# A change to a kernel

A Trainium2 kernel in raw Bass. Each change is traced through the code before it is run; then its result is given, and at the end why.

## The inputs

From the reference program:

~~~python
D_MODEL = 1024
BATCH = 1
SEQ = 512
DEPTH = 1
D_FF = 2816
A_WIDTH = 512
A_GROUPS = 8
A_GROUP_DIM = A_WIDTH // A_GROUPS
CHUNK = 128
B_HEADS = 8
B_QK_DIM = 64
B_V_DIM = 2 * B_QK_DIM
B_WIDTH = B_HEADS * B_V_DIM
ROPE_THETA = 500000.0
ROT_DIM = B_QK_DIM // 4
Q_BLOCK = 128
NORM_EPS = 1e-6
LN_EPS = 1e-5
COL_SIZES = (D_MODEL, D_MODEL, 2 * A_WIDTH,
             B_HEADS * 2 * B_QK_DIM, B_HEADS * 2 * B_QK_DIM, B_WIDTH)
IN_COLS = sum(COL_SIZES)
COL_SPLITS = tuple(int(c) for c in np.cumsum(COL_SIZES)[:-1])
_first_inputs = first_inputs
_narrow_inputs = first_inputs
D_SSM = 512
SSM_GROUP = 16
N_SSM_GROUPS = D_SSM // SSM_GROUP
SSM_STATE = 64
D_ATTN = D_MODEL - D_SSM
HEAD_DIM = 64
N_Q_HEADS = D_ATTN // HEAD_DIM
N_KV_HEADS = 2
Q_PER_KV = N_Q_HEADS // N_KV_HEADS
KV_DIM = N_KV_HEADS * HEAD_DIM
D_IN = D_SSM + D_ATTN + 2 * KV_DIM
WINDOW = 128
BLOCK = 128
N_BUCKETS = 32
MAX_DISTANCE = 128
CONV_WIDTH = 3
N_MOD = 6
EPS = 1e-6
NEG_INF = -1e30
def setup_inputs(seed=0):
    out = dict(first_inputs(seed))
    for name, value in second_inputs(seed + 1).items():
        if name != "x":
            out[name + "_2"] = value
    return out
def setup_inputs(seed=0):
    import zlib
    import numpy as np
    out = dict(_drawn_inputs(seed))
    spreads = {}
    factors = {'a_ln_gain': 4.415,
     'a_ln_bias': 4.485,
     'b_lambda_q1': 53.12,
     'norm1_w_2': 4.799,
     'lam_re_2': 64.0,
     'lam_im_2': 38.496,
     'log_dt_2': 45.56,
     'ssm_b_re_2': 48.976,
     'ssm_b_im_2': 52.64,
     'ssm_c_re_2': 53.52,
     'ssm_c_im_2': 51.296,
     'b_glu_2': 8.0,
     'q_norm_w_2': 8.0,
     'k_norm_w_2': 8.0,
     'sinks_2': 189.535,
     'out_norm_ssm_2': 6.604,
     'out_norm_attn_2': 6.439,
     'norm2_w_2': 4.353,
     'conv_b_2': 8.0}
    for name, (base, spread) in spreads.items():
        noise = np.random.default_rng([zlib.crc32(name.encode()), seed]).standard_normal(out[name].shape)
        drawn = base * np.exp(spread * noise) if base else spread * noise
        out[name] = jnp.asarray(drawn.astype(out[name].dtype))
    for name, factor in factors.items():
        out[name] = (out[name] * factor).astype(out[name].dtype)
    return out
~~~

## The kernel

This version passes the check below. Parts that the changes do not touch are left out, as marked.

~~~python
import itertools
import math
from contextlib import ExitStack
import numpy as np
import concourse.bass as bass
from concourse import mybir
F32 = mybir.dt.float32
F32R = mybir.dt.float32r
BF16 = mybir.dt.bfloat16
I32 = mybir.dt.int32
ALU = mybir.AluOpType
ACT = mybir.ActivationFunctionType
AX = mybir.AxisListType
P = 128
T = 512
# ... lines 16 to 28 left out
NS = 16
SG = 16
# ... lines 31 to 44 left out
CHUNK = 8
NC = T // CHUNK
NPOW = CHUNK + 1
QUAD = NS // 4
# ... lines 49 to 89 left out
        self.engine, self.semaphore, self.n = engine, semaphore, 0
# ... lines 91 to 94 left out
def build(nc, inp, rel_onehot, out):
    def col_major(w):
        return w.rearrange("l (k p) n -> p (l k) n", p=P)
    rot_dram = nc.dram_tensor("rotations", (P, 2, NS * NC), F32).ap()
    wb_dram = nc.dram_tensor("chunk_inputs", (P, NS, 2, 2, P // 2), F32).ap()
    ca_dram = nc.dram_tensor("chunk_outputs", (P, NS, 2, P), F32).ap()
    kernels_dram = nc.dram_tensor("chunk_kernels_in_rows", (P, NS, 2, P), F32).ap()
    tz_dram = nc.dram_tensor("chunk_kernels", (SG, NS, 2, CHUNK * SHIFT), F32).ap()
    band_dram = nc.dram_tensor("band", (NQ, P, BAND), F32)
    with ExitStack() as ctx:
# ... lines 105 to 107 left out
        def S(name):
            if name not in sems:
                sems[name] = ctx.enter_context(nc.semaphore(name))
            return sems[name]
# ... lines 112 to 158 left out
        h_hi, h_lo, tz, ca_out = overlay(
            2 * KD,
            (0, "h_hi", [P, KD, T], F32R), (KD, "h_lo", [P, KD, T], F32R),
            (0, "tz", [P, NS, 2, P], F32), (KD, "ca_out", [P, NS, 2, P], F32),
        )
        sb("h_area", [P, 2 * KD * T])
        (hid_hi, hid_lo, x_in, rows, oh, rel, gain_row, band, zero, bb, rot_ti, cc, powers, b_in, powers_back, c_in, angles8, wb_out,
         ca, wb_in, g_out, sines8, mod_acc, mod_raw) = overlay(
            2 * KF,
            (0, "hid_hi", [P, KF, T], F32R), (KF, "hid_lo", [P, KF, T], F32R),
            (0, "x_in", [P, TB, D], F32), (8, "rows", [P, 3, P], F32), (9, "oh", [33, BAND], F32),
            (10, "rel", [33, NQ], F32), (11, "gain_row", [2 * KD, P], F32), (BESIDE + 3, "band_row", [NQ, BAND], F32),
            (BESIDE, "zero", [P, ZEROS], F32),
            (BESIDE, "bb", [P, 2, NS, SG], F32), (BESIDE, "rot_ti", [P, NPOW + NC], I32), (BESIDE + 1, "cc", [P, 2, NS, SG], F32),
            (BESIDE + 2, "powers", [P, T], F32), (BESIDE + 3, "b_in", [P, 2, NS, SG], F32), (BESIDE + 3, "powers_back", [P, T], F32),
            (BESIDE + 4, "c_in", [P, 2, 4, 2, QK], F32), (BESIDE + 4, "angles8", [P, 2, NS // 2, NC], F32),
            (BESIDE + 4, "wb_out", [P, 2, 2, 2, P], F32),
            (KF + BESIDE, "ca", [P, 2, 2, 2, NPOW * SG], F32), (KF + BESIDE + 3, "wb_in", [P, 2, 2, 2, P], F32),
            (KF + BESIDE + 5, "g_out", [P, 2, P], F32), (14, "sines8", [P, 2, NS // 2, NC], F32),
# ... lines 178 to 192 left out
        (u2t, scan_t, ys, q2T, k2T, v2, wb, gate, uc, oc, rotc, yat, bias, q_sq, k_sq, pT, prob,
         z_hi, z_lo, yat_sq, ys_sq) = overlay(
            2 * KF,
            (0, "u2t", [P, NS, 2, TB, SG], F32), (12, "scan_t", [P, 4, NS // 2, NC], F32), (16, "ys", [P, 4, T], F32),
            (4, "q2T", [P, 4, T], F32), (8, "k2T", [P, NKV, T], F32), (10, "v2", [P, TB, NKV, QK], F32),
            (12, "wb", [P, NS, 2, 2, P // 2], F32), (12, "gate", [P, 4, T], F32),
            (20, "uc", [P, NS, 2, NC], F32), (20, "oc", [P, 4, T], F32), (24, "rotc", [P, 2, NS, NC], F32),
# ... lines 200 to 206 left out
        rot_t = powers[:, 3 * NS * NPOW:3 * NS * NPOW + NPOW + NC]
# ... lines 208 to 212 left out
        def u2_bank(b):
            return B[(4, 5, 6, 4)[b]]
        def u_bank(q):
            return B[(5, 6, 5, 5)[q]]
        def input_bank(half, part):
            return B[((6, 4), (5, 6))[half][part]]
        def chunk_bank(q):
            return B[(4, 7, 4, 5)[q]]
# ... lines 221 to 237 left out
        HALF = [slice(c * T // 2, (c + 1) * T // 2) for c in range(2)]
# ... lines 239 to 285 left out
        MIX2_PARTS = (("q2", 0, 2, 4), ("kv2", 2, 1, 4), ("u2", 3, 2, 4), ("glu", 5, 1, 4), ("w_out2", 6, 4, 8))
        PART = {name: (MIX + first, panels, outs) for name, first, panels, outs in MIX_PARTS}
# ... lines 288 to 319 left out
        def load_row(eng, name):
# ... lines 321 to 325 left out
            elif source.shape[1] != P:
                for c in range(4):
                    eng.dma_start(rows[at + 4 * c:at + 4 * c + 4, tile, :].rearrange("j (t p) -> j t p", t=2),
                                  source[8 * c:8 * c + 8].rearrange("(t j) p -> j t p", t=2)).then_inc(S("rows_landed"), 16)
                return
            eng.dma_start(rows[at:at + n, tile, :], source).then_inc(S("rows_landed"), 16)
        block = ctx.enter_context(nc.Block())
        @block.sync
        def _(sp):
            def load(n, source, k, c):
                if isinstance(n, int):
                    if n >= 2:
                        sp.wait_ge(S("w_split"), n - 1)
                else:
                    sp.wait_ge(S("w_split"), n[0] - 1)
                i = n if isinstance(n, int) else n[1]
                sp.dma_start(panel(w_raw, i, k, c), source).then_inc(S(f"w_landed{i % 2}"), 16)
            def load_parameters():
                for name in ROWS:
                    if name not in EARLY_ROWS:
                        load_row(sp, name)
                sp.dma_start(rel[0:32, :], inp["rel_bias_2"]).then_inc(S("rel_landed"), 16)
                sp.dma_start(oh[:], rel_onehot).then_inc(S("rel_landed"), 16)
            def load_spread():
                for tile, names in ((gains, ("b_q_norm", "b_k_norm", "q_norm_w_2", "k_norm_w_2")),
                                    (lam_in, ("b_lambda_q1", "b_lambda_k1", "b_lambda_q2", "b_lambda_k2"))):
                    for i, name in enumerate(names):
                        sp.dma_start(tile[:, i, :], inp[name][0].partition_broadcast(P)).then_inc(S("spread_landed"), 16)
                sp.dma_start(sink[:], inp["sinks_2"][0].partition_broadcast(P)).then_inc(S("spread_landed"), 16)
                sp.dma_start(log_dt[:], inp["log_dt_2"][0].partition_broadcast(P)).then_inc(S("spread_landed"), 16)
                for half in range(2):
                    sp.dma_start(s5[64 * half:64 * half + SG, 21:23, :].rearrange("h two n -> h (two n)"),
                                 inp["ssm_d_2"].rearrange("o (g h) -> h (o g)", h=SG), allow_slow_non_contiguous=True).then_inc(S("spread_landed"), 16)
                sp.dma_start(pos_i[:], inp["positions"].rearrange("o (b p) -> p (o b)", p=P),
                             allow_slow_non_contiguous=True).then_inc(S("spread_landed"), 16)
            def load_ffn(name, gate, up, gate_col, up_col, down):
# ... lines 362 to 364 left out
                if base == 0:
                    first_panel = panel(w_raw, 0, KD, PC)
                    sp.dma_start(first_panel[:, 0:KD // 2], gate_v[:, 0:KD // 2, 0:PC]).then_inc(S("w0_tables_landed"), 16)
                    sp.dma_start(first_panel[:, KD // 2:], gate_v[:, KD // 2:, 0:PC]).then_inc(S("w_landed0"), 16)
# ... lines 369 to 375 left out
                with sp.Fori(first, GU_STEPS) as i:
# ... lines 377 to 379 left out
                with sp.Fori(0, 2) as j:
# ... lines 381 to 388 left out
            def load_features(name, w, at, first=0, end=None):
                base, panels, _ = PART[name]
                for i in range(first, end or panels):
                    load(base + i, w[:, :, at + i * PC:at + (i + 1) * PC], KD, PC)
            x_v = inp["x"].rearrange("o (b p) d -> p (o b) d", p=P)
            for q in range(D // PC):
                sp.dma_start(x_in[:, :, q * PC:(q + 1) * PC], x_v[:, :, q * PC:(q + 1) * PC]).then_inc(S(f"x_landed{q}"), 16)
            load_ffn("ffn1", inp["ffn1_w_gate"], inp["ffn1_w_up"], 0, 0, inp["ffn1_w_down"])
            w_in = col_major(inp["w_in"])
            load_tokens("v_gm", w_in, W_IN_COL["v_gm"])
            load_features("u_gm", w_in, 2 * D)
            for name in ("qk0", "qk1", "qk2", "v0", "qk3", "v1"):
                load_tokens(name, w_in, W_IN_COL[name])
            load_features("g_a", w_in, 0)
            for i in range(2):
                load(PART["a_proj"][0] + i, col_major(inp["a_w_proj"])[:, :, i * T:(i + 1) * T], 4, T)
            load_features("g_b", w_in, D)
            load_features("b_proj", col_major(inp["b_w_proj"]), 0)
            load_features("w_out", col_major(inp["w_out"]), 0)
            load_ffn("ffn2", inp["ffn2_w_gate"], inp["ffn2_w_up"], 0, 0, inp["ffn2_w_down"])
# ... lines 409 to 422 stand in the diff
            out_v = out.rearrange("o (b p) d -> p (o b) d", p=P)
            for b in range(TB):
                for half in range(2):
                    sp.wait_ge(S(f"out_turned{half}"), b + 1)
                sp.dma_start(out_v[:, b, :], x_in[:, b, :]).then_inc(S("out_stored"), 16)
            sp.wait_ge(S("out_stored"), 16 * TB)
        @block.gpsimd
        def _(pool):
            done = Steps(pool, S("pool_done"))
            done(pool.memset(ones[:], 1.0))
            done(pool.memset(ident[:], 0.0))
            done(pool.memset(causal[:], 0.0))
            done(pool.affine_select(out=ident[:], in_=ident[:], compare_op=ALU.not_equal, fill=1.0, base=0,
                                    pattern=[[-1, P]], channel_multiplier=1))
            done(pool.affine_select(out=causal[:], in_=causal[:], compare_op=ALU.is_ge, fill=NEG, base=0,
                                    pattern=[[-1, P]], channel_multiplier=1))
            pool.memset(rel[32:33, :], 1.0).then_inc(S("consts_made"), 1)
            pool.wait_ge(S("consts_made"), 1)
            for i, source in enumerate((ident, causal)):
                pool.tensor_copy(mask_parts[:, i, :], source[:]).then_inc(S("consts_made"), 1)
# ... lines 443 to 502 left out
            def s5_times():
                done(pool.iota(rot_ti[:, 0:NPOW], pattern=[[1, NPOW]], base=0, channel_multiplier=0))
                done(pool.iota(rot_ti[:, NPOW:], pattern=[[CHUNK, NC]], base=0, channel_multiplier=0))
# ... lines 506 to 516 left out
            for t in range(2):
                for a in range(CHUNK):
                    late, b = divmod(a, TB)
                    at = 64 * t + SG * b
                    pool.dma_start(kernels_dram[at:at + SG, :, late, :], tz_dram[:, :, t, 2 * P * a:2 * P * a + P]).then_inc(S("kernels_stored"), 16)
# ... lines 522 to 527 left out
        def _(act):
            done = Steps(act, S("act_done"))
            def split(n, i=None):
                if i is None:
                    if n >= END:
                        return
                    i = n
                    act.wait_ge(S(f"w_landed{i % 2}"), 16 * (n // 2 + 1))
                    if n >= 2:
                        act.wait_ge(S("pe_done"), used(n - 2))
                else:
                    act.wait_ge(S(f"w_landed{i % 2}"), (n - (i % 2)) * 8 + 16)
                    act.wait_ge(S("pe_done"), (n - 2) * 4 + 4)
                act.copy(w_hi[i % 2][:], w_raw[i % 2][:]).then_inc(S("w_hi_done"), 1)
# ... lines 542 to 553 left out
            def norm_cast(name, hi=h_hi, shift=None, ks=None):
                for k in range(NORM_PARTS[name][0]) if ks is None else ks:
                    act.wait_ge(S("norm_h"), NORM_H[name] + k + 1)
                    source = tmp[:, 2 + k % 4, :]
                    if shift is None:
                        act.copy(hi[:, k, :], source).then_inc(S("norm_hi"), 1)
                    else:
                        act.activation(hi[:, k, :], source, ACT.Identity, bias=shift(k)).then_inc(S("norm_hi"), 1)
            def half_square(before, k, halves):
                wait_x(act, before, k, halves[-1])
                at = slice(HALF[halves[0]].start, HALF[halves[-1]].stop)
# ... lines 565 to 589 left out
            def stored(i, r):
# ... lines 591 to 593 left out
                act.copy(wb_out[:, r], B[(4, 7)[r]][:].rearrange("p (s w c) -> p s w c", s=2, w=2)).then_inc(S("wb_turned"), 1)
                act.wait_ge(S("wb_turned"), pair(i, r) + 1)
                for half in range(2):
                    for t in range(2):
                        act.dma_start(wb_dram[64 * t:64 * t + 64, 2 * pair(i, r):2 * pair(i, r) + 2, :, half, :],
                                      wb_out[64 * half:64 * half + 64, r, :, :, 64 * t:64 * t + 64]).then_inc(S(f"pair_stored{r}"), 16)
                act.wait_ge(S("g_read"), 8 * pair(i, r) + 8)
                for half in range(2):
                    for s in range(2):
                        own = slice(64 * half + 32 * s, 64 * half + 32 * s + SG)
                        rows_v = tz_dram[:, 2 * pair(i, r) + s, half, :]
                        act.dma_start(rows_v.rearrange("h (a c) -> h a c", a=CHUNK)[:, :, 0:P],
                                      g_out[own, r].unsqueeze(1).to_broadcast([SG, CHUNK, P])).then_inc(S(f"pair_stored{r}"), 16)
            def swiglu(name):
                base = BASE[name]
                for start, stop, _, extra in PHASES[name]:
# ... lines 610 to 620 left out
                    with act.Fori(start, stop) as i:
# ... lines 622 to 626 left out
                        for t in range(2):
                            act.wait_ge(S("hid"), i * 2 + (HID[name] + t + 3))
                            act.copy(hid_hi[:, bass.ds(i * 2 + t, 1), :], tmp[:, 2 + t:3 + t, :]).then_inc(S("hid_hi"), 1)
# ... lines 630 to 634 left out
                    if extra == 3:
                        act.wait_ge(S("angles_made"), 4)
                        for a in range(CHUNK):
                            ins = act.copy(pw_back[:, :, :, a], pw[:, :, :, CHUNK - 1 - a])
# ... lines 639 to 653 left out
            act.wait_ge(S("w0_tables_landed"), 16)
            act.copy(w_hi[0][:, 0:PANEL // 2], w_raw[0][:, 0:PANEL // 2]).then_inc(S("w0_begun"), 1)
            act.wait_ge(S("w_landed0"), 16)
            act.copy(w_hi[0][:, PANEL // 2:], w_raw[0][:, PANEL // 2:]).then_inc(S("w_hi_done"), 1)
# ... lines 658 to 705 left out
            def turned(j):
                dst = (qT, kT)[j // 2]
                for f in range(4):
                    act.wait_ge(S("qk_t"), 4 * j + f + 1)
                    act.copy(dst[:, 4 * (j % 2) + f, :], B[4 + f][:]).then_inc(S("qk_t_out"), 1)
            def queries_keys(j):
# ... lines 712 to 715 left out
                if j == 2:
                    for f in range(4):
                        act.wait_ge(S("ya_h"), 2 * f + 2)
                        act.copy(ya_hi[:, f, :], tmp[:, 4 + f % 2, :]).then_inc(S("ya_hi_out"), 1)
# ... lines 720 to 733 left out
            for f in range(2):
                act.wait_ge(S("ws_t"), f + 1)
                act.copy(wsT[:, 4 * f:4 * f + 4, :], B[6 + f][:].rearrange("p (g t) -> p g t", g=4)).then_inc(S("ws_t_out"), 1)
# ... lines 737 to 766 left out
            def a_turned(u):
# ... lines 768 to 771 left out
                act.copy(aT[:, u % 2, :keys], B[6][:, :keys]).then_inc(S("at_t_out"), 1)
            def o_out(u):
                h, i = UNITS[u]
                act.wait_ge(S("at_pv"), u + 1)
                done(act.copy(o_of(h)[:, i, :], B[7][:, 0:P]))
# ... lines 777 to 795 left out
            for h in range(HEADS):
                act.wait_ge(S("yb_h"), h + 1)
                act.copy(yb_hi[:, h, :], tmp[:, h % 4, :]).then_inc(S("yb_hi_out"), 1)
# ... lines 799 to 807 left out
            def m_hi_out(t):
                act.wait_ge(S("m_h"), t + 1)
                act.copy(m_hi[:, t, :], tmp[:, t % 4, :]).then_inc(S("m_hi_out"), 1)
# ... lines 811 to 832 left out
            for b in range(TB):
                act.wait_ge(S("pe_done"), used(n + 1, b + 1))
                act.copy(q2_raw[:, b, :], B[b][:]).then_inc(S("q2_out"), 1)
                act.activation(q_sq[:, b, :], B[b][:], ACT.Square).then_inc(S("q2_out"), 1)
            act.wait_ge(S("qk2_ssq"), 1)
            act.activation(stat[:, 0:32], stat[:, 0:32], ACT.Sqrt, scale=1.0 / QK, bias=eps_col).then_inc(S("qk2_root"), 1)
            split(n + 3)
            for b in range(TB):
                act.wait_ge(S("pe_done"), used(n + 2, b + 1))
                act.copy(k2_raw[:, b, :], B[b][:, 0:NKV * QK]).then_inc(S("kv2_out"), 1)
                act.copy(v2[:, b], B[b][:, NKV * QK:2 * NKV * QK].rearrange("p (n d) -> p n d", n=NKV)).then_inc(S("kv2_out"), 1)
            act.wait_ge(S("kv2_out"), 2 * TB)
            act.activation(k_sq[:], k2_raw[:], ACT.Square).then_inc(S("k2_sq"), 1)
            split(n + 4)
            act.wait_ge(S("qk2_ssq"), 2)
            act.activation(stat[:, 32:40], stat[:, 32:40], ACT.Sqrt, scale=1.0 / QK, bias=eps_col).then_inc(S("qk2_root"), 1)
            for f in range(6):
                act.wait_ge(S("qk2_t"), f + 1)
                if f < 4:
                    act.copy(q2T[:, f, :], B[f][:]).then_inc(S("qk2_t_out"), 1)
                else:
                    act.copy(k2T[:, f - 4, :], B[f - 2][:]).then_inc(S("qk2_t_out"), 1)
# ... lines 855 to 863 stand in the diff
            def chunk_out(q):
                act.wait_ge(S("o_made"), q + 1)
                act.copy(oc[:, q, :].rearrange("p (a j h) -> p j a h", a=CHUNK, j=4),
                         chunk_bank(q)[:].rearrange("p (j a h) -> p j a h", j=4, a=CHUNK)).then_inc(S("o_out"), 1)
            def sw_exp(u):
                b, n = SW_UNITS[u]
                lo = P if b == 0 else 0
                act.wait_ge(S("sw_max"), u + 1)
                for h in range(4):
                    p = prob[:, u % 2, h, lo:]
                    act.activation(p, p, ACT.Exp, bias=sw_cols(48, u)[:, h:h + 1], accum_out=sw_cols(56, u)[:, h:h + 1]).then_inc(S("sw_exp"), 1)
                act.activation(sw_cols(64, u), sw_cols(64, u), ACT.Exp).then_inc(S("sw_exp"), 1)
            def sw_scaled(u):
                act.wait_ge(S("sw_p"), u + 1)
                for h in range(4):
                    p = prob[:, u % 2, h, :]
                    act.activation(p, p, ACT.Identity, scale=sw_cols(80, u)[:, h:h + 1]).then_inc(S("sw_exp"), 1)
            def sw_turned(u):
                if u >= 2:
                    act.wait_ge(S("sw_pv"), u - 1)
                for i, kb in enumerate(SW_BLOCKS[u]):
                    act.wait_ge(S("sw_t"), SW_BEFORE[u] + i + 1)
                    act.copy(pT[:, u % 2, kb, :], B[2 * (u % 2) + kb][:]).then_inc(S("sw_t_out"), 1)
            def sw_out(u):
                b, n = SW_UNITS[u]
                act.wait_ge(S("sw_pv"), u + 1)
                act.copy(yat[:, 2 * n:2 * n + 2, b * P:(b + 1) * P], B[7][:, 0:2 * P].rearrange("p (j q) -> p j q", j=2)).then_inc(S("sw_out"), 1)
            def s5_gelu(tiles):
# ... lines 892 to 895 left out
                for t in tiles:
                    act.wait_ge(S("z_out"), t + 1)
                    act.copy(z_hi[:, t, :], ys[:, t, :]).then_inc(S("z_hi_out"), 1)
            def gates(tiles):
                for t in tiles:
                    act.wait_ge(S("pe_done"), used(PART["glu"][0], t + 1))
# ... lines 902 to 918 left out
            split(PART["glu"][0])
# ... lines 920 to 927 left out
            split(PART["glu"][0] + 1)
# ... lines 929 to 956 left out
            split(PART["glu"][0] + 2)
# ... lines 958 to 973 left out
            for part in range(2):
                at = slice(part * PANEL // 2, (part + 1) * PANEL // 2)
                ins = act.copy(w_hi[n % 2][:, at], w_raw[n % 2][:, at])
# ... lines 977 to 981 left out
            with act.Fori(0, GU_STEPS) as i:
# ... lines 983 to 993 left out
                for t in range(2):
                    act.wait_ge(S("hid"), i * 2 + (HID["ffn3"] + t + 3))
                    act.copy(hid_hi[:, bass.ds(i * 2 + t, 1), :], tmp[:, 4 + t:5 + t, :]).then_inc(S("hid_hi"), 1)
            down("ffn3")
            for b in range(TB):
                act.wait_ge(S("out_t"), 2 * b + 2)
                act.copy(x_in[:, b, T:D], B[(2 * b + 1) % 4][:]).then_inc(S("out_turned1"), 1)
        @block.vector
        def _(dve):
            done = Steps(dve, S("dve_done"))
            def split(n, i=None):
                if i is None:
                    if n >= END:
                        return
                    i = n
                dve.wait_ge(S("w_hi_done"), n + 1)
                if not isinstance(n, int) or n:
                    dve.wait_ge(S("w_split"), n)
                s = i % 2
                dve.tensor_tensor(w_lo[s][:], w_raw[s][:], w_hi[s][:].bitcast(F32), ALU.subtract).then_inc(S("w_split"), 1)
# ... lines 1014 to 1081 left out
            def s5_matrices():
# ... lines 1083 to 1091 left out
                for part in range(2):
                    dve.wait_ge(S("c_t"), part + 1)
                    for half in range(2):
                        own = slice(64 * half, 64 * half + 64)
                        c_v = B[4 + part][own].rearrange("p (c n) -> p c n", c=4)[:, :, 64 * half:64 * half + 64]
                        done(dve.tensor_copy(cc[own, part].rearrange("p (c j) h -> p c (j h)", c=4), c_v))
# ... lines 1098 to 1105 left out
            def s5_powers():
# ... lines 1107 to 1112 left out
                for half, s in itertools.product(range(2), range(2)):
                    own, dst = slice(64 * half, 64 * half + SG), slice(64 * half + 32 * s, 64 * half + 32 * s + SG)
                    factors = s5[own, 21:23, :].rearrange("p two n -> p (two n)").rearrange("p (k t j) -> p k t j", k=4, t=2)[:, :, half]
                    shape = [SG, 4, 4, SG]
                    done(dve.tensor_tensor(skip[dst].rearrange("p (k j) h -> p k j h", k=4), ident[own, own].unsqueeze(1).unsqueeze(1).to_broadcast(shape),
# ... lines 1118 to 1127 left out
            def prepared(i, r):
# ... lines 1129 to 1133 left out
                own = slice(2 * pair(i, r), 2 * pair(i, r) + 2)
                for n, d, table, source, dst in ((0, NPOW, pw, cc, ca), (6, CHUNK, pw_back, bb, wb_in)):
                    shape = [P, 2, d, SG]
                    a = [table[:, part, own, :].unsqueeze(3).to_broadcast(shape) for part in range(2)]
                    b = [source[:, part, own, :].unsqueeze(2).to_broadcast(shape) for part in range(2)]
# ... lines 1139 to 1156 left out
            def kernels_read(i):
                dve.wait_ge(S("pair_pe"), pair(i, 1) + 1)
                for r in range(2):
                    if i > MOD_END:
                        dve.wait_ge(S(f"pair_stored{r}"), 128 * (i - MOD_END))
                    for half in range(2):
                        for s in range(2):
                            own = slice(64 * half + 32 * s, 64 * half + 32 * s + SG)
                            g = B[5][own, P * r:P * r + P]
                            dve.tensor_tensor(g_out[own, r, 0:SG], g[:, 0:SG], skip[own, 2 * pair(i, r) + s, :], ALU.add).then_inc(S("g_read"), 1)
                            dve.tensor_copy(g_out[own, r, SG:], g[:, SG:]).then_inc(S("g_read"), 1)
# ... lines 1168 to 1179 left out
            def swiglu(name):
                base = BASE[name]
                setup = (s5_matrices, s5_first_angles, s5_second_angles, s5_powers)
                for start, stop, mods, extra in PHASES[name]:
# ... lines 1184 to 1192 left out
                    with dve.Fori(start, stop) as i:
# ... lines 1194 to 1196 left out
                        elif mods:
# ... lines 1198 to 1237 left out
            def down(name, factor, beside=()):
                base = BASE[name] + 2 * GU_STEPS
                for c in range(DOWN_PANELS):
# ... lines 1241 to 1250 left out
                    elif c % 4 == 3:
# ... lines 1252 to 1326 left out
            def s5_step():
                done(dve.tensor_scalar(lr, cols("lam_re_2"), -1e-4, None, ALU.min))
                for half in range(2):
                    own = slice(64 * half, 64 * half + 64)
                    done(dve.tensor_copy(s5[own, 15, :].rearrange("p (k j) -> p k j", k=4),
                                         log_dt[own].rearrange("p (k t j) -> p k t j", k=4, t=2)[:, :, half]))
# ... lines 1333 to 1562 left out
            p1(0)
            p1(1)
            p1_lo(0)
            half_x2(1, (6, ))
            p1_lo(1)
            half_x2(1, (7, ))
            wait_x(dve, "ffn2", KD - 1)
            p1(2)
            p1(3)
            p1_lo(2)
            p1_lo(3)
            half_root("p1", 1)
            for s in range(4, 2 * KD + 1):
                if s < 2 * KD:
                    p1(s)
                if s > 4:
                    p1_lo(s - 1)
                if s == 12:
                    split(BASE["mix2"] + 1)
            def chunks(half, between=()):
                re, im = (input_bank(half, part)[:].rearrange("p (s c) -> p s c", c=NC) for part in range(2))
                own = slice(NS // 2 * half, NS // 2 * half + NS // 2)
                cosine, sine = rotc[:, 0, own], rotc[:, 1, own]
# ... lines 1586 to 1592 stand in the diff
                dve.wait_ge(S("scan_in"), 4 * half + 2)
                done(dve.tensor_tensor(t[0], t[0], t[1], ALU.add))
                dve.wait_ge(S("scan_in"), 4 * half + 4)
                done(dve.tensor_tensor(t[2], t[2], t[3], ALU.subtract))
                for u in between:
                    sw_inverse(u)
                for s in range(NS // 2):
                    decay = s5[:, 20, NS // 2 * half + s:NS // 2 * half + s + 1].to_broadcast([P, NC])
                    for i in range(2):
                        dve.tensor_tensor_scan(t[2 * i + 1][:, s], decay, t[2 * i][:, s], 0.0, ALU.mult, ALU.add).then_inc(S("scanned"), 1)
                dve.wait_ge(S("scanned"), NS * (half + 1))
                for part, (first, second, op) in enumerate(((cosine, sine, ALU.subtract), (sine, cosine, ALU.add))):
                    done(dve.tensor_tensor(t[0], t[1], first, ALU.mult))
                    done(dve.tensor_tensor(t[2], t[3], second, ALU.mult))
                    ins = dve.tensor_tensor(state[:, part, own, 1:NC], t[0][:, :, 0:NC - 1], t[2][:, :, 0:NC - 1], op)
                    ins.then_inc(S("scan_out"), 1)
                    dve.wait_ge(S("scan_out"), 2 * half + part + 1)
            n = PART["q2"][0]
            split(n + 2)
            q_v = q2_raw[:].rearrange("p b (h d) -> p (b h) d", d=QK)
            k_v = k2_raw[:].rearrange("p b (h d) -> p (b h) d", d=QK)
# ... lines 1614 to 1657 left out
            def sw_scale(u):
                lo = P if SW_UNITS[u][0] == 0 else 0
                p = prob[:, u % 2, :, lo:]
                sw_inverse(u)
                dve.tensor_tensor(p, p, sw_cols(80, u).unsqueeze(2).to_broadcast([P, 4, 2 * P - lo]), ALU.mult).then_inc(S("sw_p"), 1)
            def z_split(tiles):
                for t in tiles:
                    dve.wait_ge(S("z_hi_out"), t + 1)
                    dve.tensor_tensor(z_lo[:, t, :], ys[:, t, :], z_hi[:, t, :].bitcast(F32), ALU.subtract).then_inc(S("z_split"), 1)
            def sw_last():
                dve.wait_ge(S("sw_t_out"), SW_BEFORE[7])
                dve.wait_ge(S("sw_pv"), 6)
                for kb in SW_BLOCKS[7]:
                    dve.wait_ge(S("sw_t"), SW_BEFORE[7] + kb + 1)
                    dve.tensor_copy(pT[:, 1, kb, :], B[2 + kb][:]).then_inc(S("sw_t_out"), 1)
                for u in (6, 7):
                    b, n = SW_UNITS[u]
                    z_split((u - 4, ))
                    dve.wait_ge(S("sw_pv"), u + 1)
                    dve.tensor_copy(yat[:, 2 * n:2 * n + 2, b * P:(b + 1) * P], B[7][:, 0:2 * P].rearrange("p (j q) -> p j q", j=2)).then_inc(S("sw_out"), 1)
            for u in (0, 2):
                sw_max(u)
                sw_max(u + 1)
                sw_scale(u)
# ... lines 1682 to 1697 stand in the diff
                dve.wait_ge(S("glu_gate"), t + 1)
                dve.tensor_tensor(ys[:, t, :], ys[:, t, :], gate[:, t, :], ALU.mult).then_inc(S("glu_out"), 1)
            norm("pa", yat, lambda k: col("out_norm_attn_2", k), hi=h_hi[:, 4:8], lo=h_lo[:, 4:8], width=T,
                 between={k + 2: lambda k=k: gated(k) for k in range(3)})
            gated(3)
            split(PART["glu"][0] + 2)
            norm("ps", ys, lambda k: col("out_norm_ssm_2", k), hi=h_hi[:, 0:4], lo=h_lo[:, 0:4], width=T)
            n, panels, _ = PART["w_out2"]
            for i in range(panels):
                for t in range(2 * i, min(2 * i + 2, KD - 1)):
                    dve.wait_ge(S("pe_done"), used(n + i, 2 * (t % 2) + 2))
                    dve.scalar_tensor_tensor(x[:, t, :], out2_bank(t)[:], mod[:, 16 + t:17 + t], x[:, t, :],
                                             ALU.mult, ALU.add).then_inc(S("mix2_x"), 1)
                if i < panels - 1:
                    split(n + i + 2)
            def half_x7(c):
                dve.wait_ge(S("pe_done"), used(n + 3, 3 + c))
                dve.scalar_tensor_tensor(x[:, 7, HALF[c]], tile7_bank(c)[:, HALF[c]], mod[:, 23:24], x[:, 7, HALF[c]],
                                         ALU.mult, ALU.add).then_inc(S("mix2_x"), 1)
            p2 = lambda s: half_h("p2", lambda k: gain2[:, 1, k:k + 1], s)
# ... lines 1718 to 1760 left out
        def _(pe):
# ... lines 1762 to 1777 left out
            def token_terms(n, k, c, b, hi, lo, k0=0, own=block_of):
                wh, wl = panel(w_hi, n, k, c), panel(w_lo, n, k, c)
                for i in range(k):
                    yield own(hi[:, k0 + i], b), wh[:, i, :]
                    yield own(hi[:, k0 + i], b), wl[:, i, :]
                    yield own(lo[:, k0 + i], b), wh[:, i, :]
# ... lines 1784 to 1787 left out
            def norm(name, only=None):
# ... lines 1789 to 1792 left out
                for d in range(direct) if only is None else only:
# ... lines 1794 to 1796 left out
                    elif name == "ps":
# ... lines 1798 to 1823 left out
            def by_k(n, banks, hi, lo, wait=None, ks=range(KD), first=0, last=KD - 1, wait_hi=None):
                wh, wl = panel(w_hi, n, KD, PC), panel(w_lo, n, KD, PC)
                for k in ks:
                    if wait_hi:
                        wait_hi(k)
                    for part, terms in enumerate((((wh, hi), (wl, hi)), ((wh, lo),))):
                        if wait and part == (1 if wait_hi else 0):
                            wait(k)
                        for t, bank in enumerate(banks):
                            at = slice(t * P, (t + 1) * P)
# ... lines 1834 to 1887 left out
            def chunk_pair(i, r):
# ... lines 1889 to 1897 left out
                at = slice(P * r, P * r + P)
                for part in range(2):
                    for half in range(2):
                        own = slice(64 * half, 64 * half + 64)
                        for s in range(2):
                            dst = slice(64 * half + 32 * s, 64 * half + 32 * s + SG)
                            mm = pe.matmul(B[5][dst, at], bb[own, part, 2 * pair(i, r) + s, :], ca[own, r, part, s, 0:P],
# ... lines 1905 to 1952 left out
            def first_sums():
                pe.wait_ge(S("rows_landed"), 16 * (len(ROWS) + 6))
                pe.wait_ge(S("x_turned"), KD + 1)
                for tile in range(3):
                    n = ROW_COUNTS[tile]
                    pe.transpose(B[4][:, tile * P:tile * P + n], rows[0:n, tile, :], ident[0:n, 0:n]).then_inc(S("rows_t"), 1)
# ... lines 1959 to 1970 left out
            def tokens(name, before, first=None, own=block_of, between=None, inside=None, bank=lambda b: B[b]):
                n = PART[name][0]
                for half in range(2):
                    pe.wait_ge(S("w_split"), n + half + 1)
                    wh, wl = panel(w_hi, n + half, 4, T), panel(w_lo, n + half, 4, T)
                    if first and half == 0:
                        for k in range(4):
                            for wait, terms in ((ready_hi, ((h_hi, wh), (h_hi, wl))), (ready, ((h_lo, wh),))):
                                wait(first)(k)
                                for b in range(TB):
                                    for i, (h, w) in enumerate(terms):
                                        mm = pe.matmul(bank(b)[:], own(h[:, k], b), w[:, k, :], start=k == 0 and wait is ready_hi and i == 0,
# ... lines 1983 to 1987 left out
                    for b in range(TB):
# ... lines 1989 to 1992 left out
                        mm = stream(bank(b)[:], token_terms(n + half, 4, T, b, h_hi, h_lo, 4 * half, own), 12, half == 0, half == 1)
# ... lines 1994 to 1999 left out
            def features(name, evac, before, hi, lo, wait=None, start=0, bank=bank_of, end=None):
                n, panels, outs = PART[name]
                for t in range(start, end or outs):
# ... lines 2003 to 2007 left out
                    elif before:
# ... lines 2009 to 2012 left out
            def turn(j):
                pe.wait_ge(S("qk_done"), j + 1)
                for f in range(4):
                    if j:
                        pe.wait_ge(S("qk_t_out"), 4 * (j - 1) + f + 1)
                    elif f >= 2:
# ... lines 2019 to 2084 left out
            def scores(u):
# ... lines 2086 to 2095 left out
                for m in range(2):
                    half = slice(64 * m, 64 * m + 64)
# ... lines 2098 to 2178 left out
            def u2_products():
                first = PART["u2"][0]
                for b, half in ((0, 0), (1, 0), (2, 0), (0, 1), (1, 1), (2, 1), (3, 0), (3, 1)):
                    if b == 0:
                        pe.wait_ge(S("w_split"), first + half + 1)
                    if (b, half) == (3, 0):
                        pe.wait_ge(S("u2_out"), 2)
                    for j, (stationary, moving) in enumerate(token_terms(first + half, 4, T, b, h_hi, h_lo, 4 * half, chunk_steps)):
                        mm = pe.matmul(u2_bank(b)[:], stationary, moving, start=half == 0 and j == 0, stop=half == 1 and j == 11)
# ... lines 2188 to 2195 left out
                pe.wait_ge(S("kv2_out"), 2 * TB)
                pe.wait_ge(S("qk2_made"), 1)
                for f in range(4):
                    for b in range(TB):
                        mm = pe.transpose(B[f][:, b * P:(b + 1) * P], q2_raw[:, b, f * P:(f + 1) * P], ident[:])
                    mm.then_inc(S("qk2_t"), 1)
            def turned_keys():
                pe.wait_ge(S("qk2_made"), 2)
                for n in range(NKV):
                    pe.wait_ge(S("qk2_t_out"), n + 3)
                    for b in range(TB):
                        head = k2_raw[:, b, n * QK:(n + 1) * QK]
                        for twice in range(2):
                            mm = pe.matmul(B[2 + n][twice * QK:(twice + 1) * QK, b * P:(b + 1) * P], head, ident[:], start=True, stop=True)
                    mm.then_inc(S("qk2_t"), 1)
            def chunk_turn(q):
                pe.wait_ge(S("u2_out"), 2 * TB)
                if q >= 2:
                    pe.wait_ge(S("u_moved"), (1, 3)[q - 2])
                for j in range(4):
# ... lines 2216 to 2233 stand in the diff
                lo = P if b == 0 else 0
                if u == 0:
                    pe.wait_ge(S("qk2_t_out"), 6)
                if u >= 2:
                    pe.wait_ge(S("sw_t_out"), SW_BEFORE[u - 1])
                for slot in range(2):
                    for odd in range(2):
                        half = slice(64 * odd, 64 * odd + 64)
                        mm = pe.matmul(B[2 * (u % 2) + odd][:, slot * 2 * P + lo:(slot + 1) * 2 * P], q2T[half, 2 * n + slot, b * P:(b + 1) * P],
                                       k2T[half, n, (b - 1) * P + lo:(b + 1) * P], start=True, stop=True)
                        if slot:
                            mm.then_inc(S("sw_s"), 1)
            def sw_turn(u):
                pe.wait_ge(S("sw_p"), u + 1)
                if u in (4, 5):
                    pe.wait_ge(S("sw_exp"), 30 + 4 * (u - 3))
                for kb in SW_BLOCKS[u]:
                    for h in range(4):
                        mm = pe.transpose(B[2 * (u % 2) + kb][:, h * P:(h + 1) * P], prob[:, u % 2, h, kb * P:(kb + 1) * P], ident[:])
                    mm.then_inc(S("sw_t"), 1)
            def sw_values(u):
                b, n = SW_UNITS[u]
                pe.wait_ge(S("sw_t_out"), SW_BEFORE[u + 1])
                if u:
                    pe.wait_ge(S("sw_out"), u)
                if u == 4:
                    pe.wait_ge(S("o_out"), 2)
                for kb in SW_BLOCKS[u]:
                    heads = pT[:, u % 2, kb, :].rearrange("p (j two q) -> p two j q", j=2, two=2)
                    for half in range(2):
# ... lines 2264 to 2286 stand in the diff
                for j in range(4):
                    for part in range(2):
                        for t in range(2):
                            own = slice(64 * t, 64 * t + 64)
                            mm = pe.matmul(chunk_bank(q)[own, j * P:(j + 1) * P], state[own, part, QUAD * q + j, :], ca_out[own, QUAD * q + j, part, :],
                                           start=False, stop=j == 3 and part == 1)
                mm.then_inc(S("o_made"), 1)
            def turn_back(q):
                pe.wait_ge(S("o_out"), q + 1)
                if q == 0:
                    pe.wait_ge(S("scan_in"), 8)
                elif q == 1:
                    pe.wait_ge(S("z_out"), 1)
                for a in range(CHUNK):
                    for t in range(2):
                        own = slice(64 * t, 64 * t + 64)
                        mm = pe.matmul(turned_bank(q)[own, a * NC:(a + 1) * NC],
                                       oc[own, q, a * NC:(a + 1) * NC], ident[own, own],
                                       start=True, stop=True)
                mm.then_inc(S("y_t"), 1)
            def glu(t, ks):
                n = PART["glu"][0]
                wh, wl = panel(w_hi, n, 4, T), panel(w_lo, n, 4, T)
                if ks[0] == 0:
# ... lines 2311 to 2313 left out
                    elif t == 1:
# ... lines 2315 to 2317 left out
                at = slice(t * P, (t + 1) * P)
# ... lines 2319 to 2329 left out
            project(6)
            sw_scores(0)
            sw_scores(1)
            project(26)
            sw_turn(0)
            project(6)
            sw_turn(1)
            sw_scores(2)
            sw_values(0)
            project(6)
            sw_scores(3)
            sw_values(1)
            project(16)
            sw_turn(2)
            chunk_turn(0)
            chunk_turn(1)
            sw_turn(3)
            sw_scores(4)
            sw_values(2)
            sw_scores(5)
            chunk_inputs(0)
# ... lines 2351 to 2370 stand in the diff
            glu(0, (0, 1))
            turn_back(2)
            sw_turn(6)
            turn_back(3)
            sw_turn(7)
            glu(1, (0, 1))
            sw_values(6)
            glu(2, (0, 1))
            sw_values(7)
            glu(0, (2, ))
            glu(1, (2, ))
            norm("pa")
            glu(2, (2, ))
            for t in range(3):
                glu(t, (3, ))
            glu(3, range(4))
            n = PART["w_out2"][0]
            def out2(i, name, ks):
                pe.wait_ge(S("w_split"), n + i + 1)
                by_k(n + i, [out2_bank(2 * i), out2_bank(2 * i + 1)], h_hi, h_lo,
                     lambda k: pe.wait_ge(S("norm_split"), NORM[name] + k % 4 + 1), ks, first=4, last=3)
# ... lines 2392 to 2486 left out
~~~

## The check

Each version is built for the chip and then run in the instruction-level simulator with its race detector on. The run must end, and the outputs must be finite and agree with the reference within bounds. A version can fail by a data race, a semaphore race, a deadlock, NaN or inf, wrong values, a read of memory that it has not written, or a refusal by the build. The simulator fills memory that was never written with NaN and refuses most reads of bytes that still belong to an earlier tile.

## Change 1, to the kernel above

~~~diff
--- before.py
+++ after.py
@@ -409,14 +409,22 @@
             w_in = col_major(inp["w_in_2"])
             load_tokens("q2", w_in, T)
             wait_x(sp, "ffn2", KD - 1)
-            sp.dma_start(wb[:], wb_dram[:]).then_inc(S("w0_tables_landed"), 16)
+            wb_to, wb_from = (tile[:].rearrange("p (w q s) i l c -> p w q (s i l c)", w=2, q=2) for tile in (wb, wb_dram))
+            sp.dma_start(wb_to[:, :, 0], wb_from[:, :, 0]).then_inc(S("w0_tables_landed"), 16)
+            for rows in range(2):
+                sp.dma_start(wb_to[64 * rows:64 * rows + 64, :, 1],
+                             wb_from[64 - 64 * rows:P - 64 * rows, :, 1]).then_inc(S("w0_tables_landed"), 16)
             sp.dma_start(rotc[:].rearrange("p w s c -> p w (s c)"), rot_dram[:]).then_inc(S("w0_tables_landed"), 16)
             load(PART["kv2"][0], w_in[:, :, 2 * T:2 * T + PC], KD, PC)
             load_tokens("u2", w_in, 0)
             load(PART["glu"][0], col_major(inp["w_glu_2"]), 4, T)
             sp.wait_ge(S("pe_done"), used(PART["u2"][0] + 1))
             sp.wait_ge(S("kernels_stored"), 32 * CHUNK)
-            sp.dma_start(tz[:], kernels_dram[:]).then_inc(S("tz_landed"), 16)
+            tz_to, tz_from = (tile[:].rearrange("p (w q s) l c -> p w q (s l c)", w=2, q=2) for tile in (tz, kernels_dram))
+            sp.dma_start(tz_to[:, :, 0], tz_from[:, :, 0]).then_inc(S("tz_landed"), 16)
+            for rows in range(2):
+                sp.dma_start(tz_to[64 * rows:64 * rows + 64, :, 1],
+                             tz_from[64 - 64 * rows:P - 64 * rows, :, 1]).then_inc(S("tz_landed"), 16)
             sp.dma_start(ca_out[:], ca_dram[:]).then_inc(S("ca_landed"), 16)
             load_features("w_out2", col_major(inp["w_out_2"]), 0)
             load_ffn("ffn3", inp["w_up_2"], inp["w_up_2"], 0, FF, inp["w_down_2"])
@@ -855,9 +863,9 @@
             def u2_moved(b):
                 first = PART["u2"][0]
                 act.wait_ge(S("pe_done"), used(first, b + 1) if b < 3 else used(first + 1))
-                for t in range(2):
-                    act.copy(u2t[:, :, t, b, :].rearrange("p (k j) h -> p k j h", k=4),
-                             u2_bank(b)[:].rearrange("p (k t j h) -> p t k j h", k=4, t=2, j=4)[:, t]).then_inc(S("u2_out"), 1)
+                for rows, blocks in ((0, slice(0, 4, 3)), (1, slice(1, 3))):
+                    act.copy(u2t[:, :, rows, b, :].rearrange("p (w q j) h -> p w q j h", w=2, q=2),
+                             u2_bank(b)[:].rearrange("p (w x j h) -> p w x j h", w=2, x=4, j=4)[:, :, blocks]).then_inc(S("u2_out"), 1)
             def u_moved(q):
                 act.wait_ge(S("u_t"), q + 1)
                 act.copy(uc[:, QUAD * q:QUAD * q + QUAD], u_bank(q)[:].rearrange("p (s c t) -> p s t c", s=QUAD, t=2)).then_inc(S("u_moved"), 1)
@@ -1586,7 +1594,7 @@
                 t = [scan_t[:, i] for i in range(4)]
                 dve.wait_ge(S("bu"), half + 1)
                 if half == 0:
-                    dve.wait_ge(S("w0_tables_landed"), 48)
+                    dve.wait_ge(S("w0_tables_landed"), 80)
                     done(dve.memset(state[:, :, :, 0:1], 0.0))
                 for i, (a, w) in enumerate(((re, cosine), (im, sine), (im, cosine), (re, sine))):
                     dve.tensor_tensor(t[i], a, w, ALU.mult).then_inc(S("scan_in"), 1)
@@ -1682,16 +1690,16 @@
                 sw_scale(u + 1)
             sw_max(4)
             sw_max(5)
-            split(PART["glu"][0])
             chunks(0, (4, 5))
             chunks(1)
             sw_max(6)
             sw_max(7)
+            split(PART["glu"][0])
             z_split((0, 1))
+            sw_scale(6)
+            sw_scale(7)
             dve.wait_ge(S("sw_out"), 6)
             dve.tensor_tensor(yat_sq[:, :, 0:3 * P], yat[:, :, 0:3 * P], yat[:, :, 0:3 * P], ALU.mult).then_inc(S("yat_squared"), 1)
-            sw_scale(6)
-            sw_scale(7)
             sw_last()
             split(PART["glu"][0] + 1)
             def gated(t):
@@ -2216,18 +2224,19 @@
                     mm = pe.transpose(u_bank(q)[:, j * P:(j + 1) * P], u2t[:, QUAD * q + j].rearrange("p t b h -> p (t b h)"), ident[:])
                 mm.then_inc(S("u_t"), 1)
             def chunk_inputs(half):
-                pe.wait_ge(S("w0_tables_landed"), 48)
+                pe.wait_ge(S("w0_tables_landed"), 80)
                 pe.wait_ge(S("u_moved"), 2 + 2 * half)
                 if half:
                     pe.wait_ge(S("scan_in"), 4)
-                for s in range(NS // 2):
-                    st = NS // 2 * half + s
-                    for part in range(2):
+                for s in range(QUAD):
+                    for first_part in range(2):
                         for late in range(2):
                             for t in range(2):
-                                own = slice(64 * t, 64 * t + 64)
-                                mm = pe.matmul(input_bank(half, part)[own, s * NC:(s + 1) * NC], wb[own, st, part, late, :],
-                                               uc[own, st, late, :], start=late == 0, stop=late == 1)
+                                own, other = slice(64 * t, 64 * t + 64), slice(64 - 64 * t, P - 64 * t)
+                                for j, part, rows in ((s, first_part, own), (QUAD + s, 1 - first_part, other)):
+                                    st = NS // 2 * half + j
+                                    mm = pe.matmul(input_bank(half, part)[rows, j * NC:(j + 1) * NC], wb[own, st, part, late, :],
+                                                   uc[own, st, late, :], start=late == 0, stop=late == 1)
                 mm.then_inc(S("bu"), 1)
             def sw_scores(u):
                 b, n = SW_UNITS[u]
@@ -2264,23 +2273,22 @@
                         mm = pe.matmul(B[7][64 * half:64 * half + 64, 0:2 * P].rearrange("p (j q) -> p j q", j=2), v2[:, b - 1 + kb, n, :],
                                        heads[:, half], start=kb == SW_BLOCKS[u][0], stop=kb == SW_BLOCKS[u][-1])
                 mm.then_inc(S("sw_pv"), 1)
-            def within_chunks(q):
-                if q == 0:
-                    pe.wait_ge(S("tz_landed"), 16)
+            def within_chunks(half):
+                if half == 0:
+                    pe.wait_ge(S("tz_landed"), 48)
                     pe.wait_ge(S("scan_in"), 4)
-                elif q == 1:
                     pe.wait_ge(S("sw_out"), 4)
-                elif q == 2:
+                else:
                     pe.wait_ge(S("o_out"), 1)
-                else:
                     pe.wait_ge(S("scan_in"), 8)
                 for j in range(4):
                     for late in range(2):
                         for t in range(2):
-                            own = slice(64 * t, 64 * t + 64)
+                            own, other = slice(64 * t, 64 * t + 64), slice(64 - 64 * t, P - 64 * t)
                             later = P // 2 * late
-                            pe.matmul(chunk_bank(q)[own, j * P + later:(j + 1) * P], uc[own, QUAD * q + j, late, :], tz[own, QUAD * q + j, late, later:],
-                                      start=j == 0 and late == 0, stop=False)
+                            for q, rows in ((2 * half, own), (2 * half + 1, other)):
+                                pe.matmul(chunk_bank(q)[rows, j * P + later:(j + 1) * P], uc[own, QUAD * q + j, late, :],
+                                          tz[own, QUAD * q + j, late, later:], start=j == 0 and late == 0, stop=False)
             def from_states(q):
                 pe.wait_ge(S("ca_landed"), 16)
                 pe.wait_ge(S("scan_out"), 2 * (q // 2) + 2)
@@ -2351,20 +2359,18 @@
             chunk_turn(2)
             sw_values(3)
             chunk_turn(3)
+            chunk_inputs(1)
             within_chunks(0)
-            chunk_inputs(1)
-            within_chunks(1)
             sw_turn(4)
             sw_turn(5)
             from_states(0)
             from_states(1)
             sw_scores(6)
             sw_scores(7)
-            within_chunks(2)
+            within_chunks(1)
             turn_back(0)
             sw_values(4)
             turn_back(1)
-            within_chunks(3)
             sw_values(5)
             from_states(2)
             from_states(3)
~~~

### Trace

1. The hunks in order.
- SP: the single load of `wb` becomes three loads that swap partition halves for odd quads. The load of `tz` changes the same way. `w0_tables_landed` now ends at 80 and `tz_landed` at 48.
- ACT `u2_moved`: chooses which 64-column blocks go to which half of `u2t`; two `u2_out` increments per call remain.
- DVE `chunks`: the wait goes from 48 to 80.
- DVE order: `split(glu)` moves behind `sw_max(7)`, and `sw_scale(6)` and `sw_scale(7)` move ahead of the `sw_out` wait.
- PE `chunk_inputs`: two matmuls per trip, the second going to the other half and the other part bank.
- PE `within_chunks(half)`: covers two quads, with waits merged.
- PE order: `chunk_inputs(1)` comes before `within_chunks(0)`, and `within_chunks(1)` replaces calls 2 and 3.

2. Semaphore totals. `w0_tables_landed` gets 16 from the first weight panel, 3 x 16 from `wb` and 16 from `rotc`, which is 80. Both printed table waits say 80. ACT's wait of 16 concerns the first panel, and the later loads are issued behind `wait_x(sp, "ffn2", KD - 1)`, so they cannot supply that count. `tz_landed` gets 3 x 16 = 48 and the wait says 48. Only the full total is used, so completion order among the three DMAs does not matter.

3. DMA shapes. `wb` is [128, 16, 2, 2, 64], viewed as p, w=2, q=2, 1024. `wb_to[:, :, 0]` covers quads 0 and 2 unchanged. With rows=0, destination partitions 0..63 take source 64..127; with rows=1, destination 64..127 takes 0..63. `tz` is [128, 16, 2, 128] and its view has the same form. Every byte is written once and the partition stays in dim 0. Does the loop name `rows` hide the tile `rows`? In the SP function it becomes local, but `load_row` is defined outside and keeps the tile. In `u2_moved` and `chunk_inputs` the name is local to the helper; `first_sums` is a separate function. No printed use is broken.

4. `u2_moved`. The old column order was (k t j h). With k=(w q), x is 2q+t. For rows=0, x = 0 and 3: q0 takes t0 and q1 takes t1. For rows=1, x = 1 and 2: q0 takes t1 and q1 takes t0. Sizes are 2*4*4*16 = 512. After the transpose, odd quads have t1 on partitions 0..63, matching the swapped tables. Is the operand legal? It is written as four free dims. The destination dims w, q, j step 128 uniformly, and in the source j and h are contiguous. The SBUF page of the Trainium skill gives operands a 4-D element layout with partitions counted separately, so this copy's operands likely fit. These are PSUM reads of 4-byte data by ACT.

5. `chunk_inputs` values. Take half=0, s=0, first_part=0, late=0. The matmuls are:
- A: inputs 0..63, output 0..63, B6, columns 0..63.
- B: inputs 0..63, output 64..127, B4, columns of j=4, with part=1.
- C: inputs 64..127, output 64..127, B6.
- D: inputs 64..127, output 0..63, B4.

For odd quads, inputs 0..63 hold t1 and go to state rows 64..127, so `state` keeps its old layout. The last trip, s=3 and first_part=1, covers j=3 part 1 and j=7 part 0. Together the trips fill all eight j for both parts.

6. Do two `start` flags clear each other? In one (s, first_part) trip, each bank half has just one open group: A on B6 low, B on B4 high, C on B6 high, D on B4 low. The late=1 matmuls add to those columns before the next starts. Had `part` been equal for both, A and D would share B6 low, and D's start would clear A's bits. `1 - first_part` prevents that.

7. Row tiles. D of first_part=0, late=1 uses row tile 64 and writes B4 partitions 0..63. The next matmul, A of first_part=1, uses row tile 0 and writes B4 partitions 0..63 in other columns. No wait lies between. The PSUM page of the Trainium skill says different row tiles writing one bank and quadrant together can collide; the TensorE page says matmuls start and complete in program order yet overlap in time. The same meeting recurs at each change of s, on B6. The old loop kept each bank half on one row tile, so this exposure is new. Whether the race detector treats two matmuls of one queue as a conflict is not shown by the code; the values are in disjoint columns and the queue order is fixed. This remains an open risk.

8. `within_chunks`. Half 0 puts q0 in B4 diagonally and q1 in B7 crosswise; half 1 uses B4 and B5. Each bank half thus sees one row tile here. Start is true only at j=0, late=0, once per bank half; later columns find clear bits and overwrite, and late=1 adds in columns 64..127 of its block. `from_states` adds with start=False. Between them, `sw_turn(4)` and `sw_turn(5)` use B0..B3. B7 low changes from row tile 64 to row tile 0 only after those full-row transposes.

9. Bank reuse with the new order.
- `chunk_inputs(1)` writes B5 and B6: `u_moved >= 4` frees the last use of B5 by `chunk_turn(3)`, and `scan_in >= 4` covers the reads of B6.
- `within_chunks(0)` writes B4 and B7: `scan_in >= 4` covers B4, and `sw_out >= 4` covers B7 after `sw_values(3)`.
- `within_chunks(1)` writes B4 after `o_out >= 1` and B5 after `scan_in >= 8`.
- `sw_values(4)` reuses B7 only after `o_out >= 2`.

Does B5 meet `turn_back`? `turned_bank` is left out. The removed `within_chunks(3)` wrote B5 after both turns with no `z_out` wait, which points to another bank, though the definition is not printed.

10. Deadlock on PE. `sw_out >= 4` needs `sw_values(3)`, already issued, and `within_chunks` itself signals nothing. The eight `scan_in` increments need both `chunk_inputs`, each issued before the waits. `o_out` 1 follows `from_states(0)`, which comes before `within_chunks(1)`.

11. The moved split. `load(n)` waits for `w_split >= n-1`. The first `w_out2` panel needs only the split before glu; the tz and ca loads stand ahead of it. The second needs split(glu), reached after `sw_max(7)`, which needs `sw_scores(7)`, issued before any `glu`. ACT's `split(glu + 2)` waits for `used(n - 2)` from PE anyway. No printed wait inside `chunks` or `sw_max` depends on that split, though the body of `sw_max` is hidden.

12. The moved scales. `sw_scale(6)` needs the exponentials of unit 6, which need `sw_max(6)`, earlier on DVE. It edits `prob[:, 0]` in place, and `sw_turn(6)` waits for `sw_p`. The `yat_sq` work keeps `sw_out >= 6`. ACT's order for units 6 and 7 is partly left out. `sw_out` for units up to 5 needs only PE work that is independent of scales 6 and 7, so neither order closes a cycle.

13. Weighing. Counts, layout permutation, bank reuse and accumulation bits all agree. The riskiest new access is the crosswise write `input_bank(half, part)[rows, ...]`; its bits are protected by `1 - first_part`, and its values by disjoint columns. The row-tile meeting of step 7 is the one serious doubt and would surface as a bank conflict if the detector models it. The forecast is a pass, with that doubt weighing heavily.

Verdict before the run: it passes the check (chance of passing: 62 in 100).

### Result

The version failed with a data race.

~~~text
PsumBankConflict: PSUM bank conflict (core 0): PE WRITE(bank4) and the earlier PE WRITE(bank4) both use PSUM bank 4, partitions 0-31, and nothing orders them: the earlier instruction is PE instruction #5871 and engine PE is only synchronized with PE instructions through #5851. PSUM collision: two Tensor Engine matmuls from different row tiles (stationary operands at SBUF partitions 64 and 0, tiling mode 64x64) write the same PSUM bank quadrant (partitions 0-63 and 0-63) without ordering. The PE array runs different row tiles of one tiling mode concurrently; on trn2 this is NRT error 1004 (PSUM_COLLISION) at 4 or more fp32 columns per matmul and silently wrong sums at 1-2 columns.
Prior Instruction I-11476 :  PE Matmult out=[dt.float32@bank4_set+256:[[512, 64], [1, 64]]] in=[dt.float32@uc_set+131648:[[2048, 64], [1, 64]], dt.float32@wb_set+263360:[[4096, 64], [1, 64]]] start_tensor_calc=False stop_tensor_calc=True tile_size=(64, 64) tile_position=(64, 0) 
Current Instruction I-11477 :  PE Matmult out=[dt.float32@bank4_set:[[512, 64], [1, 64]]] in=[dt.float32@uc_set:[[2048, 64], [1, 64]], dt.float32@wb_set+128:[[4096, 64], [1, 64]]] start_tensor_calc=True stop_tensor_calc=False tile_size=(64, 64) tile_position=(0, 0) 
Prior Instruction Traceback:
  File
~~~

## Trying a fix

Step 7 found it: prior I-11476 is D (rows 64, bank4+256), current I-11477 is A of `first_part=1` (rows 0, bank4). The phases need a completion wait between them. `from_states(1)` likewise follows crosswise `within_chunks(0)` on B7 unsynchronized; step 8's transposes signal nothing back to PE.

~~~diff
--- before.py
+++ after.py
@@ -1593,5 +1593,5 @@
                 cosine, sine = rotc[:, 0, own], rotc[:, 1, own]
                 t = [scan_t[:, i] for i in range(4)]
-                dve.wait_ge(S("bu"), half + 1)
+                dve.wait_ge(S("bu"), 2 * half + 2)
                 if half == 0:
                     dve.wait_ge(S("w0_tables_landed"), 80)
@@ -2229,6 +2229,9 @@
                 if half:
                     pe.wait_ge(S("scan_in"), 4)
-                for s in range(QUAD):
-                    for first_part in range(2):
+                for first_part in range(2):
+                    if first_part:
+                        mm.then_inc(S("bu"), 1)
+                        pe.wait_ge(S("bu"), 2 * half + 1)
+                    for s in range(QUAD):
                         for late in range(2):
                             for t in range(2):
@@ -2288,7 +2291,10 @@
                             later = P // 2 * late
                             for q, rows in ((2 * half, own), (2 * half + 1, other)):
-                                pe.matmul(chunk_bank(q)[rows, j * P + later:(j + 1) * P], uc[own, QUAD * q + j, late, :],
-                                          tz[own, QUAD * q + j, late, later:], start=j == 0 and late == 0, stop=False)
+                                mm = pe.matmul(chunk_bank(q)[rows, j * P + later:(j + 1) * P], uc[own, QUAD * q + j, late, :],
+                                               tz[own, QUAD * q + j, late, later:], start=j == 0 and late == 0, stop=False)
+                mm.then_inc(S("bu"), 1)
             def from_states(q):
+                if q % 2:
+                    pe.wait_ge(S("bu"), q // 2 + 5)
                 pe.wait_ge(S("ca_landed"), 16)
                 pe.wait_ge(S("scan_out"), 2 * (q // 2) + 2)
~~~

With `first_part` outermost, each bank half has one row tile per phase, and the wait separates the phases. `bu` reaches 1 and 2, then 3 and 4, in `chunk_inputs`, and 5 and 6 in `within_chunks`; DVE waits for 2 and 4, `from_states(1)` and `from_states(3)` for 5 and 6. PE has issued each counted increment before its own wait. A left-out `bu` waiter, the hidden `turned_bank` or the moved DVE work could still fail. Chance of passing: 80 in 100.

The patched version passed the check.

The run confirms the two passes of `chunk_inputs` and the `bu` counts; it was not run on a chip. The patch cures the fault, giving up overlap between passes. The B7 wait was not tested alone, and the try's "unsynchronized" is not settled for `from_states(1)`: `sw_turn(5)` waits for ACT's `sw_scaled(5)`, and whether ACT runs `sw_turned(4)` before that is left out. `from_states(3)` was already ordered through `sw_out` 5. The cause's "signal nothing back to PE" is false: `sw_t` leads to `sw_t_out`, which `sw_scores(6)` awaits, but only after `from_states(1)`.

## Why change 1 failed

The PSUM page of the Trainium skill decides it: different row tiles must not write one bank and quadrant at once, and software must order them; queue order is not enough. Before the change `own` chose both input and output rows, in `within_chunks` and `from_states` too, so each bank half kept one row tile. A chip would be harmed: at 64 fp32 columns the page gives error 1004.

The trace in hindsight. Step 7 found the exact pair and said "No wait lies between". It then left it open because the detector's treatment "is not shown by the code". The PSUM page that it cited states the collision as measured and says software must order such writes. Disjoint columns and queue order do not help, as the rule goes by bank and quadrant. Step 13 should therefore have ranked this certain adjacency above a pass.

Step 8 also had no ground to close B7 on "only after those full-row transposes". No printed wait before `from_states(1)` covers completion of `within_chunks(0)`: `scan_out` follows from `chunk_inputs`, the waits in `sw_turn(4)` rest on earlier scores, and so do those in `sw_turn(5)` unless ACT's left-out order puts `sw_turned(4)` before `sw_scaled(5)`. This may be a second fault, but the failing run stopped before it, and the patched version guards it with the `bu` wait in `from_states`.

The trace also did not follow B5 from `within_chunks(1)` to `from_states(3)`, but that pair was already ordered: between them `sw_values(5)` waits for `sw_out` 5, which needs the completion of `sw_values(4)`, issued after `within_chunks(1)`, and matmuls complete in program order.

To carry over. When a change alters which row tiles write a PSUM bank, or in what order, list for each bank and quadrant the row tile of successive matmuls. Wherever it changes within one tiling mode, require a wait that covers the completion of the earlier write, or an explicit drain, even between neighbours on the PE queue with disjoint columns.
